# A change to a kernel

A Trainium2 kernel in Tile. Each change is traced through the code before it is run; then its result is given, and at the end why.

## The inputs

From the reference program:

~~~python
D_MODEL = 1024
BATCH = 1
SEQ = 512
DEPTH = 2
D_MIX = D_MODEL
POOL_WIDTH = 256
POOL_WINDOWS = (2, 4, 8, 16)
POOL_GROUP = POOL_WIDTH // len(POOL_WINDOWS)
NSA_HEADS = 8
HEAD_DIM = 64
NSA_WIDTH = NSA_HEADS * HEAD_DIM
NSA_KV_HEADS = 2
NSA_REP = NSA_HEADS // NSA_KV_HEADS
KV_WIDTH = NSA_KV_HEADS * HEAD_DIM
CMP_BLOCK = 32
CMP_STRIDE = 16
CMP_HIDDEN = 128
SLC_BLOCK = 64
SLC_TOP_N = 16
WINDOW = 512
Q_BLOCK = 128
ROPE_THETA = 10000.0
FORCE_BONUS = 1e4
NEG_INF = -1e30
SSM_WIDTH = 256
SSM_GROUP = 16
SSM_GROUPS = SSM_WIDTH // SSM_GROUP
SSM_STATE = 64
DT_MIN = 1e-3
DT_MAX = 1e-1
D_FF = 2816
LN_EPS = 1e-5
ALPHA = (2.0 * DEPTH) ** 0.25
BETA = (8.0 * DEPTH) ** -0.25
IN_COLS = POOL_WIDTH + NSA_WIDTH + 6 * KV_WIDTH + 3 * NSA_HEADS + SSM_WIDTH
SPLITS = (POOL_WIDTH,
          POOL_WIDTH + NSA_WIDTH,
          POOL_WIDTH + NSA_WIDTH + 6 * KV_WIDTH,
          POOL_WIDTH + NSA_WIDTH + 6 * KV_WIDTH + 3 * NSA_HEADS)
~~~

The reference program's inputs, by name, type and shape:

~~~text
x: float32 [1, 512, 1024]
ln_g: float32 [2, 3, 1024]
ln_b: float32 [2, 3, 1024]
ffn1_in: float32 [2, 1024, 5632]
ffn1_out: float32 [2, 2816, 1024]
ffn2_in: float32 [2, 1024, 5632]
ffn2_out: float32 [2, 2816, 1024]
w_in: float32 [2, 1024, 1816]
w_out: float32 [2, 1024, 1024]
pool_w: float32 [2, 4, 64, 64]
pool_scale: float32 [2, 256]
cmp_pe_k: float32 [2, 32, 64]
cmp_pe_v: float32 [2, 32, 64]
cmp_k_w1: float32 [2, 2048, 128]
cmp_k_w2: float32 [2, 128, 64]
cmp_v_w1: float32 [2, 2048, 128]
cmp_v_w2: float32 [2, 128, 64]
ssm_lam_re: float32 [2, 16, 64]
ssm_lam_im: float32 [2, 16, 64]
ssm_log_dt: float32 [2, 16]
ssm_b_re: float32 [2, 16, 64, 16]
ssm_b_im: float32 [2, 16, 64, 16]
ssm_c_re: float32 [2, 16, 16, 64]
ssm_c_im: float32 [2, 16, 16, 64]
ssm_d: float32 [2, 16, 16]
ssm_glu_w: float32 [2, 256, 256]
ssm_glu_b: float32 [2, 256]
~~~

## The kernel

This version passes the check below. Parts that the changes do not touch are left out, as marked.

~~~python
from contextlib import ExitStack
import concourse.bass as bass
import concourse.tile as tile
from concourse import mybir
from concourse._compat import with_exitstack
F32 = mybir.dt.float32
F32R = mybir.dt.float32r
AF = mybir.ActivationFunctionType
ALU = mybir.AluOpType
AX = mybir.AxisListType
PSUM = bass.MemoryType.PSUM
L = 2
SEQ = 512
NT = SEQ // 128
D = 1024
KD = D // 128
FF = 2816
KF = FF // 128
ALPHA = (2.0 * L) ** 0.25
EPS = 1e-5
NEG = -1e30
GELU_C = 0.7978845608028654
GELU_A = 0.044715
EULER = 2.718281828459045
INV_2PI = 0.15915494309189535
MAGIC = 12582912.0
PI2_A = 6.28125
PI2_B = 0.0019340515136718750
PI2_C = 1.2556659146363256e-06
W_SLOT = 1040
CH = 4
NCH = SEQ // CH
CONST_COLS = dict(ident=128, cos=256, sin=256, invw=2, corr=32, row31=1)
MASK_COLS = 256
BLOB_COLS = dict(wp=256, ps=2, gw=512, gb=2,
                 w2k=128, w2v=64, pek=16, pev=16)
PAR_COLS = dict(lr=16, li=16, ldt=16)
def offsets(cols):
    out, at = {}, 0
    for name, n in cols.items():
        out[name] = (at, n)
        at += n
    return out, at
CONST_OFF, CONST_N = offsets(CONST_COLS)
BLOB_OFF, BLOB_N = offsets(BLOB_COLS)
PAR_OFF, PAR_N = offsets(PAR_COLS)
class Weights:
    QUAD = ("x1g", "x1u", "x2g", "x2u", "x4", "x3g", "x3u")
    def __init__(self, nc, stage, split, items, slots):
        self.nc, self.stage, self.split, self.items, self.slots = nc, stage, split, items, slots
        self.loads, self.first = [], []
        for kind, aps in items:
            self.first.append(len(self.loads))
            self.loads += [(ap, n, kind == "raw", i % 2 if kind == "x1g" else 0)
                           for i, (ap, n) in enumerate(aps)]
        self.first.append(len(self.loads))
        self.loaded = {}
        self.n_loaded = 0
        self.ready = {}
        self.n_ready = 0
        self.live = set()
        self.alt = {}
        self.hold = len(items)
        self.raws = self.sums = None
        self.quad = {}
    def load(self, upto):
        while self.n_loaded < min(upto, len(self.loads)):
            i = self.n_loaded
            ap, n, raw, second = self.loads[i]
            if second and self.raws is None:
                break
            self.n_loaded += 1
            if raw:
                continue
            if second:
                t = self.raws.tile([128, 1024], F32, tag="sb", name=f"sb{i}")
            else:
                t = self.stage.tile([128, 1024], F32, tag="st", name=f"st{i}")
            self.nc.sync.dma_start(t[:, :n], ap)
            self.loaded[i] = t
    def parts(self, hi, lo, t):
        self.nc.scalar.activation(hi, t, AF.Copy)
        self.nc.vector.tensor_tensor(lo, t, hi.bitcast(F32), op=ALU.subtract)
    def prep(self):
        nc, i = self.nc, self.n_ready
        kind, aps = self.items[i]
        l0 = self.first[i]
        self.n_ready += 1
        if kind == "raw":
            self.load(l0 + 6)
            t = self.split.tile([128, W_SLOT], F32, tag="wh", name=f"wh{i}")[:, :1024]
            nc.sync.dma_start(t[:, :aps[0][1]], aps[0][0])
            self.live.add(i)
            self.ready[i] = t
            return
        if i in self.alt:
            pool, th, tl = self.alt[i], "u", "u"
            hi, lo = (pool.tile([128, 1024], F32R, tag=g, name=f"{n}{i}") for g, n in ((th, "wh"), (tl, "wl")))
        else:
            self.live.add(i)
            at = slice(0, 1024) if kind == "unit" else slice(W_SLOT - 1024, W_SLOT)
            hi, lo = (self.split.tile([128, W_SLOT], F32R, tag=g, name=f"{g}{i}")[:, at] for g in ("wh", "wl"))
        self.ready[i] = (hi, lo)
        if kind == "unit":
            self.load(l0 + 1)
            t, n = self.loaded.pop(l0), aps[0][1]
            self.parts(hi[:, :n], lo[:, :n], t[:, :n])
            self.load(l0 + 4)
            return
        if kind == "x1g":
            self.load(l0 + 4)
            self.quad = {c: self.loaded.pop(l0 + k) for k, c in enumerate(("ga", "gb", "ua", "ub"))}
        self.quad_item(kind, hi, lo)
        self.load(l0 + 4)
    def quad_item(self, kind, hi, lo):
        ve, po, q = self.nc.vector, self.nc.gpsimd, self.quad
        f, r = slice(0, 512), slice(512, 1024)
        if kind == "x4":
            for h, n in ((f, "gb"), (r, "ub")):
                self.parts(hi[:, h], lo[:, h], q[n][:, r])
            return
        g = kind[2]
        a, b = q[g + "a"], q[g + "b"]
        if kind[:2] == "x1":
            s = self.sums.tile([128, 1024], F32, tag="u", name="sum" + g)
            q[g + "s"] = s
            po.tensor_tensor(s[:, f], b[:, f], b[:, r], op=ALU.add)
            src = a
        elif kind[:2] == "x2":
            src = q[g + "s"]
            ve.tensor_tensor(src[:, r], src[:, f], a[:, f], op=ALU.subtract)
            po.tensor_tensor(b[:, f], a[:, f], b[:, f], op=ALU.subtract)
        else:
            src = b
            ve.tensor_tensor(b[:, r], a[:, r], q[g + "s"][:, r], op=ALU.subtract)
        self.parts(hi, lo, src)
    def pump(self, n=1, full=False):
        for _ in range(n):
            i = self.n_ready
            if i >= min(len(self.items), self.hold):
                break
            if i not in self.alt and len(self.live) >= self.slots - (not full):
                break
            if self.items[i][0] == "x1g" and self.raws is None:
                break
            self.prep()
    def get(self, i):
        while self.n_ready <= i:
            self.prep()
        return self.ready[i]
    def done(self, i, n=1, full=False):
        self.ready.pop(i, None)
        self.live.discard(i)
        self.pump(n, full)
class Trunk:
    def __init__(self, ctx, tc, io, plan):
        self.tc, self.nc, self.io, self.plan = tc, tc.nc, io, plan
        nc = self.nc
        self.const = ctx.enter_context(tc.tile_pool(name="const", bufs=1))
        self.stage = ctx.enter_context(tc.tile_pool(name="stage", bufs=3))
        self.slots = 6
        self.wpool = ctx.enter_context(tc.tile_pool(name="wsplit", bufs=self.slots))
        self.small = ctx.enter_context(tc.tile_pool(name="small", bufs=8))
        self.psum = ctx.enter_context(tc.tile_pool(name="psum", bufs=8, space=PSUM))
        self.n_ps = 0
        self.h = self.const.tile([128, NT, D], F32, name="h")
        prm = ("mag", "cos", "sin", "fr", "fi", "a1r", "a1i", "a2r", "a2i", "a3r", "a3i", "a4r", "a4i")
        self.prm = {n: self.const.tile([128, 16], F32, name="prm_" + n) for n in prm[:2]}
        self.xh = self.const.tile([128, KD, SEQ], F32R, name="xh")
        self.xl = self.const.tile([128, KD, SEQ], F32R, name="xl")
        self.cst = self.const.tile([128, CONST_N], F32, name="cst")
        self.expo = self.const.tile([128, 1], F32, name="expo")
        self.ident_r = self.const.tile([128, 128], F32R, name="ident_r")
        self.mask_r = self.const.tile([128, 128], F32R, name="mask_r")
        self.cmask = self.const.tile([128, NT, 32], F32, name="cmask")
        self.blob = self.const.tile([128, BLOB_N], F32, name="blob")
        self.par = self.const.tile([128, PAR_N], F32, name="par")
        self.bd = self.const.tile([128, 2, 256], F32, name="bd")
        self.hb = self.const.tile([128, 2], F32, name="hb")
        self.prm |= {n: self.const.tile([128, 16], F32, name="prm_" + n) for n in prm[2:]}
        self.unit_at = {}
        self.prepared = False
        self.W = Weights(nc, self.stage, self.wpool, self.weight_items(), self.slots)
    def c(self, name):
        o, n = CONST_OFF[name]
        return self.cst[:, o:o + n]
    def f(self, name):
        o, n = BLOB_OFF[name]
        return self.blob[:, o:o + n]
    def bank(self, name="b"):
        self.n_ps += 1
        return self.psum.tile([128, 512], F32, tag="ps", name=f"{name}{self.n_ps}")
    def weight_items(self):
        io, items = self.io, []
        def add(key, aps, kind="unit"):
            self.unit_at.setdefault(key, len(items))
            items.extend((kind, [(a, a.shape[-1])]) for a in aps)
        for kind, l in self.plan:
            if kind in ("f1", "f2"):
# ... lines 200 to 202 left out
                for j in range(n, KF, 2):
                    at = [io[w_in][l, u] for u in (2 * j, 2 * j + 2, 2 * j + 1, 2 * j + 3)]
                    self.unit_at["quad", kind, l, j] = len(items)
                    items.extend((k, [(a, 1024) for a in at] if k == "x1g" else []) for k in Weights.QUAD)
                self.unit_at["out", kind, l] = len(items)
                add((kind, l), [io[w_out][l, k] for k in range(KF)])
            else:
                key = (kind, l)
                add(key, [io["w_b"][l, u] for u in range(4)] + [io["w_s"][l, u] for u in range(2)]
                    + [io["w_t"][l, u] for u in range(2)])
                add(key, [io["w1k"][l, u] for u in range(2)], "raw")
                add(key, [io["w_c"][l, u, :, :n] for u, n in enumerate((840, 840, 560))])
                add(key, [io["w1v"][l, u] for u in range(2)], "raw")
                add(key, [io["w_a"][l, u] for u in range(4)]
                    + [io["w_out"][l, k] for k in (0, 1, 6, 7, 2, 3, 4, 5)])
        return items
    def start(self):
        nc, io, W = self.nc, self.io, self.W
        st = [W.stage.tile([128, 1024], F32, tag="st", name=f"st{u}") for u in range(2)]
        hi = [W.split.tile([128, W_SLOT], F32R, tag="wh", name=f"wh{u}")[:, :1024] for u in range(2)]
        lo = [W.split.tile([128, W_SLOT], F32R, tag="wl", name=f"wl{u}")[:, :1024] for u in range(2)]
        def parts(h, l, src):
            nc.scalar.activation(h, src, AF.Copy)
            nc.vector.tensor_tensor(l, src, h.bitcast(F32), op=ALU.subtract)
        with self.tc.tile_pool(name="x_in", bufs=8) as xp:
            warm = xp.tile([128, SEQ], mybir.dt.bfloat16, name="warm", bufs=1)
            nc.vector.memset(warm, 0.0)
            ps = self.bank("warm")
            for _ in range(WARM):
                nc.tensor.matmul(ps, lhsT=warm[:, :128], rhs=warm, start=True, stop=True)
            ts = [xp.tile([128, SEQ], F32, tag="xt", name=f"xt{k}") for k in range(KD)]
            def piece(u, c, run):
                if run:
                    parts(hi[u][:, c], lo[u][:, c], st[u][:, c])
                else:
                    nc.sync.dma_start(st[u][:, c], W.loads[u][0][:, c])
            def column(k, run):
                if run:
                    parts(self.xh[:, k], self.xl[:, k], ts[k])
                else:
                    nc.sync.dma_start(ts[k], io["xT"][k])
            a, b = slice(0, 256), slice(256, 1024)
            for run in (False, True):
                piece(0, a, run)
                column(0, run)
                piece(1, a, run)
                column(1, run)
                piece(0, b, run)
                column(2, run)
                piece(1, b, run)
                for k in range(3, KD):
                    column(k, run)
                if not run:
                    W.n_loaded = 2
                    W.load(3)
        for u in range(2):
            W.ready[u] = (hi[u], lo[u])
            W.live.add(u)
        W.n_ready = 2
        nc.gpsimd.memset(self.expo, -0.5)
        nc.gpsimd.memset(self.bd, 0.0)
    def mm3(self, out, ah, al, bh, bl, start, stop, skip=False):
        mm = self.nc.tensor.matmul
        mm(out, lhsT=ah, rhs=bh, start=start, stop=False, skip_group_check=skip)
        mm(out, lhsT=ah, rhs=bl, start=False, stop=False, skip_group_check=skip)
        mm(out, lhsT=al, rhs=bh, start=False, stop=stop, skip_group_check=skip)
    def m_tile(self, u, ps, c0, c1):
        self.m_tiles([u], [ps], c0, c1)
    def m_tiles(self, us, ps, c0, c1):
        ws = [self.W.get(u) for u in us]
        for k in range(KD):
            w = slice(128 * k, 128 * k + 128)
            for (wh, wl), p in zip(ws, ps):
                self.mm3(p[:, c0:c1], wh[:, w], wl[:, w], self.xh[:, k, c0:c1],
                         self.xl[:, k, c0:c1], k == 0, k == KD - 1)
    def norm_a(self, t, ps, scale, eps):
        st = self.norm_stats(t)
        for f in range(2):
            self.norm_sum(t, f, ps, scale)
        for f in range(2):
            self.norm_half(t, f, st)
        return self.norm_end(t, st, eps)
    def norm_stats(self, t):
        return self.small.tile([128, 2, 6], F32, tag="bn", name=f"bn{t}")
    def norm_sum(self, t, f, ps, scale):
        h = self.h[:, t, 512 * f:512 * f + 512]
        self.nc.vector.scalar_tensor_tensor(h, h, scale, ps[f], op0=ALU.mult, op1=ALU.add)
    def norm_half(self, t, f, st):
        self.nc.vector.bn_stats(st[:, f], self.h[:, t, 512 * f:512 * f + 512])
    def norm_end(self, t, st, eps):
        nc = self.nc
        mv = self.small.tile([128, 4], F32, tag="mv", name=f"mv{t}")
        nc.vector.bn_aggr(mv[:, 0:2], st)
        nc.vector.tensor_scalar(mv[:, 2:3], mv[:, 1:2], eps, None, op0=ALU.add)
        nc.gpsimd.tensor_tensor(mv[:, 2:3], mv[:, 2:3], self.expo, op=ALU.pow)
        return mv
    def store(self, t, c):
        self.nc.sync.dma_start(self.io["out"][0, 128 * t:128 * t + 128, c], self.h[:, t, c])
    def norm_b(self, t, mv, c=slice(0, D)):
        nc, h = self.nc, self.h[:, t, c]
        nc.vector.scalar_tensor_tensor(h, h, mv[:, 0:1], self.g[:, c], op0=ALU.subtract, op1=ALU.mult)
        nc.vector.scalar_tensor_tensor(h, h, mv[:, 2:3], self.b[:, c], op0=ALU.mult, op1=ALU.add)
        if self.last:
            self.store(t, c)
    def norm_c(self, t, mv, c):
        nc, po, h = self.nc, self.nc.gpsimd, self.h[:, t, c]
        po.tensor_tensor(mv[:, 3:4], mv[:, 0:1], mv[:, 2:3], op=ALU.mult)
        po.tensor_scalar(mv[:, 3:4], mv[:, 3:4], -1.0, None, op0=ALU.mult)
        nc.scalar.activation(h, h, AF.Identity, scale=mv[:, 2:3], bias=mv[:, 3:4])
        po.tensor_tensor(h, h, self.g[:, c], op=ALU.mult)
        po.tensor_tensor(h, h, self.b[:, c], op=ALU.add)
        self.store(t, c)
    def to_xt(self, t):
        nc = self.nc
        ident = self.c("ident")
        q = slice(128 * t, 128 * t + 128)
        for f in range(2):
            ps = self.bank("tx")
# ... lines 321 to 327 left out
    def load_gb(self, g, b, l, i):
        nc, io = self.nc, self.io
        self.g, self.b = g, b
        nc.sync.dma_start(self.g, io["ln_g"][l, i].partition_broadcast(128))
        nc.sync.dma_start(self.b, io["ln_b"][l, i].partition_broadcast(128))
    def tail_and_head(self, tail, ps, scale, eps, nxt):
        W, last = self.W, self.last
        def norm(t):
            self.norm_b(t, self.norm_a(t, ps[t], scale, eps))
# ... lines 337 to 340 left out
        if last:
            mv = self.norm_a(2, ps[2], scale, eps)
            self.norm_c(2, mv, slice(CUT, D))
            st = self.norm_stats(3)
            for f in range(2):
# ... lines 346 to 348 left out
                if f == 0:
                    self.norm_b(2, mv, slice(0, CUT))
            mv = self.norm_end(3, st, eps)
            for f in range(2):
                self.norm_b(3, mv, slice(512 * f, 512 * f + 512))
            return None
        self.to_xt(0)
# ... lines 356 to 362 left out
        if nxt[0] == "mix":
            hp = [self.bank("b") for _ in range(2)]
            for t in range(2):
                for k, _ in enumerate(self.tokens(u0, 512, 2, t, hp[t])):
                    if k == XT_AT[t]:
                        self.to_xt(2 + t)
            W.pump(2, full=True)
            return hp
        hp = [self.bank("hd") for _ in range(4)]
        for i in range(4):
            self.m_tile(u0 + i, hp[i], 0, 256)
            if i in (1, 2):
                self.to_xt(1 + i)
        W.pump(2, full=True)
        for i in range(4):
            self.m_tile(u0 + i, hp[i], 256, 512)
        return hp
    def project(self, lhs, u0, ks, tail_ks, ps, prefetch=None):
        W, mm = self.W, self.nc.tensor.matmul
        first = ks[0] if ks else tail_ks[0]
        def one(t, k, u, last, fs=(0, 1)):
            ah, al = lhs(k)
            wh, wl = W.get(u)
            q = slice(128 * t, 128 * t + 128)
            for a, w, end in ((ah, wh, False), (ah, wl, False), (al, wh, last)):
                for f in fs:
                    mm(ps[t][f], lhsT=a[:, q], rhs=w[:, 512 * f:512 * f + 512],
                       start=(k == first and a is ah and w is wh), stop=end)
        for i, k in enumerate(ks):
            if prefetch:
                prefetch(i)
            for t in range(NT):
                one(t, k, u0 + i, False)
            W.done(u0 + i, 2 if len(ks) - i <= 6 else 1)
        if prefetch:
            prefetch(len(ks))
        u1 = u0 + len(ks)
        def tail(t, i0, i1, fs=(0, 1)):
            for i in range(i0, i1):
                one(t, tail_ks[i], u1 + i, i == len(tail_ks) - 1, fs)
        return tail
    def ffn(self, kind, l, head, nxt):
        nc, W, u0 = self.nc, self.W, self.unit_at[kind, l]
# ... lines 406 to 408 left out
        with ExitStack() as c:
            ap = c.enter_context(self.tc.tile_pool(name="act", bufs=12 if with_quads else 13))
            e = ExitStack()
            if with_quads:
                tp = e.enter_context(self.tc.tile_pool(name="quads", bufs=1, side="right"))
                W.raws = e.enter_context(self.tc.tile_pool(name="raws", bufs=2, side="right"))
                W.sums = ap
                op = e.enter_context(self.tc.tile_pool(name="outs", bufs=2, side="right"))
            else:
                gb = c.enter_context(self.tc.tile_pool(name="gb", bufs=1))
            for k in range(KF - TAIL, KF):
                W.alt[uo + k] = ap
            acts = []
            first = head is None
            def finish_pair(j, g, u):
                if j % 2 == 0:
                    acts.append(ap.tile([128, 2, SEQ], F32, tag="u", name=f"a{j}"))
                a = acts[-1][:, j % 2]
                nc.scalar.activation(a, g, AF.Silu)
                nc.vector.tensor_tensor(a, a, u, op=ALU.mult)
            steps = iter(())
            if kind == "f1":
                self.s5_ctx = ExitStack()
                self.s5p = self.s5_ctx.enter_context(self.tc.tile_pool(
                    name="s5p", bufs=1, side="right", reuse_waits="tile"))
                steps = self.extras(l, ap)
            if with_quads:
                xs = self.x_sums(tp, ap)
            for j in range(QUADS_FROM if with_quads else KF):
                u = u0 + 2 * j
                if head is not None and j < 2:
                    g, p = head[2 * j], head[2 * j + 1]
                    W.done(u)
                    W.done(u + 1)
                elif head is None and j == 0:
                    g, p = self.bank("g"), self.bank("u")
                    self.m_tiles([u, u + 1], [g, p], 0, SEQ)
# ... lines 446 to 454 left out
                if j == 8:
                    self.load_gb(*(gb.tile([128, D], F32, name=n) for n in ("ln_g", "ln_b")), l, ln_i)
                if first and j == 2:
                    nc.sync.dma_start(self.cst, self.io["const"])
                    nc.sync.dma_start(self.par, self.io["par"])
                if first and 4 <= j < 4 + NT:
                    t = j - 4
                    nc.sync.dma_start(self.h[:, t], self.io["x"][128 * t:128 * t + 128])
                if j >= 3 if first else j >= 1:
                    next(steps, None)
            if with_quads:
                late = None
# ... lines 467 to 469 left out
                e.close()
                W.raws = None
                pp = c.enter_context(self.tc.tile_pool(name="parts", bufs=3, side="right"))
                gb = c.enter_context(self.tc.tile_pool(name="gb", bufs=1, side="right"))
                self.load_gb(*(gb.tile([128, D], F32, name=n) for n in ("ln_g", "ln_b")), l, ln_i)
# ... lines 475 to 477 left out
            def split(k):
                if k >= KF or k in parts:
                    return
                p = pp.tile([128, 2, SEQ], F32R, tag="u", name=f"ap{k}")
                a = acts[k // 2][:, k % 2]
                nc.scalar.activation(p[:, 0], a, AF.Copy)
                nc.vector.tensor_tensor(p[:, 1], a, p[:, 0].bitcast(F32), op=ALU.subtract)
                parts[k] = (p[:, 0], p[:, 1])
            def prefetch(i):
                for k in range(i, min(i + 2, KF)):
                    split(k)
                if i == KF - TAIL:
                    for k in range(KF - TAIL, KF):
                        split(k)
            ps = [[self.bank("o") for _ in range(2)] for _ in range(NT)]
            tail = self.project(lambda k: parts[k], uo, list(range(KF - TAIL)),
                                list(range(KF - TAIL, KF)), ps, prefetch)
            return self.tail_and_head(tail, ps, 2.0 * ALPHA, 4.0 * EPS, nxt)
    def x_sums(self, pool, ap):
        nc, ve, po = self.nc, self.nc.vector, self.nc.gpsimd
        th, tl = (pool.tile([128, 4, 4, 256], F32R, name=n) for n in ("th", "tl"))
        pool.tile([128, 56], F32, name="pad")
        def x(i, j):
            s = slice(4 * i - 4, 4 * i), slice(256 * j - 256, 256 * j)
            return self.xh[:, s[0], s[1]], self.xl[:, s[0], s[1]]
        def f(a):
            return a.bitcast(F32)
        t1, t2, t3, t4, d1, d3 = (ap.tile([128, 4, 256], F32, tag="u", name=n)
                                  for n in ("t1", "t2", "t3", "t4", "d1", "d3"))
        x11, x12, x21, x22 = x(1, 1), x(1, 2), x(2, 1), x(2, 2)
        def sub(eng, o, a, b):
            eng.tensor_tensor(o, a, b, op=ALU.subtract)
        def add(eng, o, a, b):
            eng.tensor_tensor(o, a, b, op=ALU.add)
        def split(i, t):
            nc.scalar.activation(th[:, i], t, AF.Copy)
            sub(ve, tl[:, i], t, f(th[:, i]))
# ... lines 515 to 518 left out
        add(ve, t1, t1, d1)
        split(0, t1)
        sub(ve, t2, f(x22[0]), t1)
        add(ve, t2, t2, f(x22[1]))
        add(po, t3, t3, d3)
        split(1, t2)
        sub(ve, t4, t2, f(x21[0]))
        sub(ve, t4, t4, f(x21[1]))
        split(3, t4)
        split(2, t3)
        t = [(th[:, i], tl[:, i]) for i in range(4)]
        return {1: x11, 2: x21, 3: x22, 4: t[3], 5: t[0], 6: t[1], 7: t[2]}
    def quad(self, u, xs, ap, op, acts, before):
        nc, ve, W = self.nc, self.nc.vector, self.W
        at = {n: u + i for i, n in enumerate(Weights.QUAD)}
        ba, bb, bc, bd = (self.bank(n) for n in ("qa", "qb", "qc", "qd"))
        def product(i, bank, item, half, start):
            xh, xl = xs[i]
            for g in range(2):
                n = item if item == "x4" else item + "gu"[g]
                wh, wl = W.get(at[n])
                o = bank[:, 256 * g:256 * g + 256]
                for k in range(4):
                    w = slice(512 * (g if item == "x4" else half) + 128 * k,
                              512 * (g if item == "x4" else half) + 128 * k + 128)
                    first, last = start and k == 0 and g == 0, k == 3 and g == 1
                    self.mm3(o, wh[:, w], wl[:, w], xh[:, k], xl[:, k], first, last, not start)
                if (i, item) in ((6, "x2"), (2, "x1"), (3, "x3")) or (item == "x4" and g == 1):
                    W.done(at[n], full=True)
        vw = op.tile([128, 2, SEQ], F32, tag="vw", name="vw")
        u2 = op.tile([128, SEQ], F32, tag="u2", name="u2")
# ... lines 550 to 562 left out
        def after():
            a = ap.tile([128, 2, SEQ], F32, tag="u", name="aq")
# ... lines 565 to 568 left out
            ve.tensor_tensor(u2, u2, bc, op=ALU.add)
            g, p = slice(0, 256), slice(256, 512)
            nc.scalar.activation(a[:, 0, g], ba[:, g], AF.Silu)
            nc.scalar.activation(a[:, 1].rearrange("p (i n) -> p i n", i=2), vw[:, :, g], AF.Silu)
# ... lines 573 to 578 left out
    def extras(self, l, ap):
        if ("mix", l) not in self.plan:
            return
        nc, ve, po = self.nc, self.nc.vector, self.nc.gpsimd
        nc.sync.dma_start(self.blob, self.io["blob"][l])
        if not self.prepared:
            self.prepared = True
            mk = ap.tile([128, MASK_COLS], F32, tag="u", name="mk")
# ... lines 587 to 594 left out
    def s5_matrices(self, l, ap):
        nc, ve, po = self.nc, self.nc.vector, self.nc.gpsimd
        s8 = slice(8 * l, 8 * l + 8)
        prm = {n: t[:, s8] for n, t in self.prm.items()}
        sp = self.s5p
        self.er, self.ei, self.gr, self.gi, self.tm, self.tabc, self.tabs = (
            sp.tile([128, 8, 128], F32, name=n) for n in ("er", "ei", "gr", "gi", "tm", "tabc", "tabs"))
        def slot(name):
            return ap.tile([128, 8, 128], F32, tag="u", name=name)
        def cmul(outr, outi, xr, xi, yr, yi, t):
            po.tensor_tensor(outr, xr, yr, op=ALU.mult)
            po.tensor_tensor(t, xi, yi, op=ALU.mult)
            po.tensor_tensor(outr, outr, t, op=ALU.subtract)
            po.tensor_tensor(outi, xr, yi, op=ALU.mult)
            po.tensor_tensor(t, xi, yr, op=ALU.mult)
            po.tensor_tensor(outi, outi, t, op=ALU.add)
        raw = slot("s5raw").rearrange("p a b -> p (a b)")
        nc.sync.dma_start(raw, self.io["s5raw"][l])
        br, bi, cr, ci = (raw[:, 256 * i:256 * i + 256].rearrange("p (j g c) -> p j g c", j=8, g=2)
                          for i in range(4))
        dm = slot("s5d").rearrange("p a b -> p (a b)")[:, :256]
        nc.sync.dma_start(dm, self.io["s5d"][l])
        def wide(a):
            return a.unsqueeze(2).unsqueeze(3).to_broadcast([128, 8, 2, 16])
# ... lines 619 to 622 left out
        def sub(m, s):
            return m.rearrange("p j (g s c) -> p j g s c", g=2, s=CH)[:, :, :, s]
# ... lines 625 to 635 left out
        for j in range(8):
# ... lines 637 to 639 left out
            nc.tensor.matmul(o, lhsT=ebi[:, j], rhs=nfci[:, j].rearrange("p g c -> p (g c)"),
                             start=False, stop=True)
            if j % 2 and j < 7:
                yield
        kks = slot("s5kk").rearrange("p a b -> p (a b)")[:, :256]
# ... lines 645 to 670 left out
        while n < NCH:
            lo, hi = slice(0, n), slice(n, 2 * n)
            cn = tc[:, :, n - 1:n].to_broadcast([128, 8, n])
            sn = ts[:, :, n - 1:n].to_broadcast([128, 8, n])
            cmul(tc[:, :, hi], ts[:, :, hi], tc[:, :, lo], ts[:, :, lo], cn, sn, tmp[:, :, :n])
            n *= 2
    def s5_params(self, ap):
        nc, ve, po = self.nc, self.nc.vector, self.nc.gpsimd
        P = {n: self.par[:, o:o + m] for n, (o, m) in PAR_OFF.items()}
        lr, li, ldt = P["lr"], P["li"], P["ldt"]
        wk = ap.tile([128, 32, 16], F32, tag="u", name="s5p")
        used = [0]
        def tmp():
            used[0] += 1
            return wk[:, used[0] - 1]
        def tt(a, b, op, out=None):
            out = tmp() if out is None else out
            ve.tensor_tensor(out, a, b, op=op)
            return out
        def ts(a, s1, op0, s2=None, op1=None, out=None):
            out = tmp() if out is None else out
            if op1 is None:
                ve.tensor_scalar(out, a, s1, None, op0=op0)
            else:
                ve.tensor_scalar(out, a, s1, s2, op0=op0, op1=op1)
            return out
        def stt(a, s, b, op0, op1, out=None):
            out = tmp() if out is None else out
            ve.scalar_tensor_tensor(out, a, s, b, op0=op0, op1=op1)
            return out
# ... lines 701 to 734 left out
        def cmul(outr, outi, xr, xi, yr, yi):
            tt(xr, yr, ALU.mult, out=x)
            tt(xi, yi, ALU.mult, out=y)
            tt(x, y, ALU.subtract, out=x)
            tt(xr, yi, ALU.mult, out=y)
            tt(xi, yr, ALU.mult, out=outi)
            tt(y, outi, ALU.add, out=outi)
            ve.tensor_copy(outr, x)
# ... lines 743 to 751 left out
    def tokens(self, u0, n, per, t, ps, pump=1):
        q = slice(128 * t, 128 * t + 128)
        for k in range(KD):
            wh, wl = self.W.get(u0 + k // per)
            c = slice(n * (k % per), n * (k % per) + n)
            self.mm3(ps, self.xh[:, k, q], self.xl[:, k, q], wh[:, c], wl[:, c],
                     k == 0, k == KD - 1)
            if t == NT - 1 and (k % per == per - 1 or k == KD - 1):
                self.W.done(u0 + k // per, pump)
            yield
# ... lines 762 to 779 left out
    def pair_t(self, ps, col, src):
        self.nc.tensor.transpose(ps[:, col:col + 128], src.rearrange("p r d -> p (r d)"),
                                 self.c("ident"))
    def k_parts(self, ps, t):
        nc, q = self.nc, slice(128 * t, 128 * t + 128)
        p4 = ps.rearrange("p (b q) -> p b q", b=4)
        nc.scalar.activation(self.kh[:, :, q], p4, AF.Copy)
        nc.vector.tensor_tensor(self.kl[:, :, q], p4, self.kh[:, :, q].bitcast(F32), op=ALU.subtract)
    def q_parts(self, ps, t):
        nc = self.nc
        p3 = ps.rearrange("p (j q) -> p j q", q=128)
        dst = self.qs[t].rearrange("p (j i) q -> p i j q", i=2)
        r = slice(0, 64), slice(64, 128)
        for i in range(2):
            nc.scalar.activation(dst[r[i], i], p3[r[i]], AF.Copy, scale=0.125)
            nc.vector.scalar_tensor_tensor(dst[r[1 - i], i], p3[r[i]], 0.125, dst[r[i], i].bitcast(F32),
                                           op0=ALU.mult, op1=ALU.subtract)
    def c_parts(self, kd, ps, t):
        a, s = 128 * t, 1 if t == 0 else 0
        for g in range(2):
            src = ps[64 * g:64 * g + 64, :128]
            self.nc.scalar.activation(kd[0:64, g, a:a + 128], src, AF.Copy)
            self.nc.scalar.activation(kd[64:128, g, a + s - 1:a + 127], src[:, s:128], AF.Copy)
    def compress_1(self, kd, w1, ps, col):
        for m in range(16):
            self.nc.tensor.matmul(ps[:, col:col + 93], lhsT=w1[m // 8][:, 128 * (m % 8):128 * (m % 8) + 128],
                                  rhs=kd[:, :, 2 * m:2 * m + 481:16],
                                  start=m == 0, stop=m == 15)
    def compress_2(self, pool, hid):
        nc, ve = self.nc, self.nc.vector
        x = pool.tile([128, 2, 62], F32, tag="cx", name="cx")
        w = pool.tile([128, 2, 62], F32, tag="cw", name="cw")
        bias = pool.tile([128, 2], F32, tag="cb", name="cb")
        gl = pool.tile([128, 2, 2, 32], F32, tag="cg", name="cg")
# ... lines 814 to 825 left out
    def gelu_arg(self, x, w):
        nc, ve = self.nc, self.nc.vector
        ve.tensor_tensor(w, x, x, op=ALU.mult)
        ve.tensor_scalar(w, w, GELU_A, 1.0, op0=ALU.mult, op1=ALU.add)
        ve.tensor_tensor(w, w, x, op=ALU.mult)
        nc.scalar.activation(w, w, AF.Tanh, scale=GELU_C)
# ... lines 832 to 842 left out
        hi, lo = self.kc[:, :, 0], self.kc[:, :, 1]
        nc.scalar.activation(hi, k3, AF.Copy, scale=0.5)
        nc.vector.scalar_tensor_tensor(lo, k3, 0.5, hi.bitcast(F32), op0=ALU.mult, op1=ALU.subtract)
# ... lines 846 to 850 left out
    def pool_in(self, hp):
        u = self.slot("pool").rearrange("p (g t) -> p g t", g=2)
        self.nc.gpsimd.memset(u[:, :, 0:16], 0.0)
        for g in range(2):
            self.nc.scalar.activation(u[:, g, 16:528], hp[g], AF.Copy)
        return u
# ... lines 857 to 872 left out
    def pool_out(self, b):
        nc = self.nc
        for g in range(2):
            ps = self.bank("po")
            nc.tensor.matmul(ps, lhsT=self.f("wp")[:, 128 * g:128 * g + 128], rhs=b[:, g, 16:528],
                             start=True, stop=True)
            sc = self.f("ps")[:, g:g + 1]
            nc.scalar.activation(self.xh[:, g], ps, AF.Copy, scale=sc)
            nc.vector.scalar_tensor_tensor(self.xl[:, g], ps, sc, self.xh[:, g].bitcast(F32),
                                           op0=ALU.mult, op1=ALU.subtract)
# ... lines 883 to 885 left out
        def tiles(name):
            return self.slot(name)[:, :1024].rearrange("p (j m) -> p j m", j=8)
        def flat(x):
            return x.rearrange("p j m -> p (j m)")
# ... lines 890 to 917 left out
        hr, hi = tiles("s5hr"), tiles("s5hi")
# ... lines 919 to 988 left out
    def attention(self, pool, ready, fill):
# ... lines 990 to 992 left out
        PC, O, S, P, PT = {}, {}, {}, {}, {}
        def cmp_scores(t):
# ... lines 995 to 999 left out
            st = self.small.tile([128, 3, 8], F32, tag="cst", name=f"cst{t}")
            p = pool.tile([128, 8, 32], F32, tag="pc", name=f"pc{t}")
            s3 = pool.tile([128, 8, 32], F32, tag="sc", name=f"sc{t}", bufs=1)
# ... lines 1003 to 1014 left out
        def cmp_trans(t):
            p = PC[t].rearrange("p h c -> p (h c)")
            ps = self.bank("ct")
            for g in range(2):
                nc.tensor.transpose(ps[:, 128 * g:128 * g + 128], p[:, 128 * g:128 * g + 128], ident)
            pt = pool.tile([128, 2, 128], F32, tag="pct", name=f"pct{t}")
            nc.scalar.activation(pt.rearrange("p g q -> p (g q)"), ps[:, :256], AF.Copy)
            PC[t] = pt
        def scores(x):
            t, hp, b = x
            q, n, g = slice(128 * t, 128 * t + 128), 128 * t + 128, hp // 2
            nm = self.small.tile([128, 2], F32, tag="nm", name="nm")
            sm = self.small.tile([128, 2], F32, tag="sum", name="sum")
            p = pool.tile([128, 2, SEQ], F32, tag="p", name="p", bufs=LAG)
            hs = [2 * hp, 2 * hp + 1]
            on_pe = t < MASK_PE
            if t == 0:
# ... lines 1032 to 1035 left out
                s3 = pool.tile([128, 2, 128], F32, tag="s0", name="s0")
# ... lines 1037 to 1076 left out
        def scale(x):
            t, hp, b = x
            n = 128 * t + 128
            p, sm = P[x]
            ve.reciprocal(sm, sm)
            c = 3 * 2 * hp + 1 + b
            ve.tensor_scalar(p[:, 0, :n], p[:, 0, :n], sm[:, 0:1], gt[:, t, c:c + 1],
                             op0=ALU.mult, op1=ALU.mult)
            nc.gpsimd.tensor_tensor(sm[:, 1:2], sm[:, 1:2], gt[:, t, c + 3:c + 4], op=ALU.mult)
            nc.gpsimd.tensor_tensor(p[:, 1, :n], p[:, 1, :n], sm[:, 1:2].to_broadcast([128, n]),
                                    op=ALU.mult)
        def trans(x):
            t, hp, b = x
            n = 128 * t + 128
            p, _ = P.pop(x)
            pt = pool.tile([128, 2, SEQ], F32, tag="pt", name="pt")
            for i in range(2):
                ps = self.bank("pt")
                for k in range(t + 1):
                    nc.tensor.transpose(ps[:, 128 * k:128 * k + 128], p[:, i, 128 * k:128 * k + 128], ident)
                nc.scalar.activation(pt[:, i, :n], ps[:, :n], AF.Copy)
            PT[x] = pt
        def values(x):
            t, hp, b = x
            g, q = hp // 2, slice(128 * t, 128 * t + 128)
            if hp == 0 and b == 0:
                O[t] = self.bank("o")
            o = O[t][:, 128 * hp:128 * hp + 128]
            if b == 0:
                mm(o, lhsT=self.bd[:, g, 128 * (hp % 2):128 * (hp % 2) + 128], rhs=PC[t][:, g],
                   start=True, stop=False)
            pt = PT.pop(x)
            for k in range(t + 1):
                for i in range(2):
                    mm(o[64 * i:64 * i + 64], lhsT=self.v[:, b, k, 64 * g:64 * g + 64],
                       rhs=pt[:, i, 128 * k:128 * k + 128], start=False,
                       stop=b == 1 and k == t, tile_position=(0, 64 * i))
            if hp == 3 and b == 1:
                o3 = O[t].rearrange("p (h q) -> p h q", q=128)
                nc.scalar.activation(self.xh[:, 2:6, q], o3, AF.Copy)
                ve.tensor_tensor(self.xl[:, 2:6, q], o3, self.xh[:, 2:6, q].bitcast(F32),
                                 op=ALU.subtract)
# ... lines 1119 to 1135 left out
    def mixer(self, l, head, nxt):
        nc, W, tc, io = self.nc, self.W, self.tc, self.io
        u0 = self.unit_at["mix", l]
        with ExitStack() as c:
            mp = c.enter_context(tc.tile_pool(name="mix", bufs=1, reuse_waits="tile"))
            u4 = c.enter_context(tc.tile_pool(name="u4", bufs=8, reuse_waits="tile"))
            self.slot = lambda name: u4.tile([128, 1056], F32, tag="u", name=name)
            self.kk = mp.tile([128, 4, 2, SEQ], F32R, name="kk")
            self.kh, self.kl = self.kk[:, :, 0], self.kk[:, :, 1]
            self.v = mp.tile([128, 2, NT, 128], F32, name="v")
            self.kc = mp.tile([128, 2, 2, 32], F32R, name="kc")
            self.gt = mp.tile([128, NT, 32], F32, name="gt")[:, :, :24]
# ... lines 1148 to 1152 left out
            def bg(n):
                for _ in range(n):
                    next(steps, None)
            late = []
            def flush():
                while late:
                    late.pop(0)[1]()
            def q_t(a, t):
                self.qs[t] = mp.tile([128, 8, 128], F32R, tag="qs", name=f"qs{t}", bufs=2)
                ps = self.bank("qt")
                for j in range(4):
                    self.pair_t(ps, 128 * j, a[:, 2 * j:2 * j + 2])
                self.q_parts(ps, t)
            def a_tile(t):
                ps = self.bank("a")
                yield from self.tokens(ua, 512, 2, t, ps, pump=0)
                a, _ = self.rope(ps, 8, 8, t, nc.gpsimd)
                late.append([4, lambda: q_t(a, t)])
            def granules():
                for t in range(1, NT):
                    yield from a_tile(t)
                self.projected = True
            rest = granules()
            def fill(n=1):
                for _ in range(n):
                    next(rest, None)
                    if late:
                        late[0][0] -= 1
                        if late[0][0] <= 0:
                            late.pop(0)[1]()
            with ExitStack() as e:
                p1 = e.enter_context(tc.tile_pool(name="early", bufs=1))
                kd = {}
                def new_kd(n, eng):
                    kd[n] = p1.tile([128, 3, SEQ], F32, tag="kd", name=f"kd{n}")
                    eng.memset(kd[n][:, 2], 0.0)
                    eng.tensor_copy(kd[n][:, 2, 0:32:2], self.f("pe" + n))
                    eng.memset(kd[n][64:128, :, 511:512], 0.0)
                def k_t(a, r, t):
                    ps = self.bank("kt")
                    for i in range(4):
                        self.pair_t(ps, 128 * i, r[:, i])
                    self.k_parts(ps, t)
                    c_t("k", a[:, :2], t)
                def c_t(n, a, t):
                    ps = self.bank("ct")
                    self.pair_t(ps, 0, a)
                    self.c_parts(kd[n], ps, t)
                def b_end(t, ps):
                    a, r = self.rope(ps, 6, 2, t, nc.vector)
                    nc.scalar.activation(self.v[:, 0, t], ps[:, 384:512], AF.Copy)
                    late.append([0, lambda: k_t(a, r, t)])
# ... lines 1205 to 1209 left out
                def u_rows(i):
                    ps = self.bank("s")
                    self.m_tile(us + i, ps, 0, SEQ)
                    W.done(us + i)
                    nc.scalar.activation(ut[:, i], ps.rearrange("p (m s) -> p s m", s=CH), AF.Copy)
                def u_tokens(i):
                    ps = self.bank("ut")
                    for s in range(CH):
                        nc.tensor.transpose(ps[:, 128 * s:128 * s + 128], ut[:, i, s], self.c("ident"))
                    nc.scalar.activation(
                        utok.rearrange("p (g s c) -> p s g c", g=16, s=CH)[:, :, 8 * i:8 * i + 8],
                        ps.rearrange("p (s g c) -> p s g c", s=CH, g=8), AF.Copy)
# ... lines 1222 to 1245 left out
                for t in range(NT):
# ... lines 1247 to 1256 left out
                    vc = p1.tile([128, 2, 64], F32, tag="vc", name=f"vc{t}", bufs=2)
# ... lines 1258 to 1277 left out
            ap = at.enter_context(tc.tile_pool(name="attn", bufs=2, side="right", reuse_waits="tile"))
            def ready(t):
                while t not in self.qs:
                    fill()
            def during(s):
                fill()
                if s >= 14 and self.projected and pooled:
                    self.pool_out(pooled.pop())
                if s >= 24:
                    W.pump()
                bg(1)
# ... lines 1289 to 1292 left out
            tail = c.enter_context(tc.tile_pool(name="tail", bufs=8, side="right", reuse_waits="tile"))
# ... lines 1294 to 1302 left out
    def run(self):
        self.start()
        head = None
        for i, (kind, l) in enumerate(self.plan):
            nxt = self.plan[i + 1] if i + 1 < len(self.plan) else None
            self.last = nxt is None
            head = self.ffn(kind, l, head, nxt) if kind != "mix" else self.mixer(l, head, nxt)
TAIL = 4
CUT = 640
MASK_PE, LAG = 2, 4
WARM = 8
QUADS_FROM = 4
XT_AT = 7, 5
PLAN = [(k, l) for l in range(L) for k in ("f1", "mix", "f2")]
@with_exitstack
def trunk_kernel(ctx, tc, io, plan=PLAN):
    Trunk(ctx, tc, io, plan).run()
def host_layout(inputs):
# ... lines 1321 to 1328 left out
    def m_tiles(w, starts):
        w = w.reshape(L, KD, 128, -1)
        t = np.stack([w[:, :, :, s:s + 128] for s in starts], 1)
        return t.transpose(0, 1, 3, 2, 4).reshape(L, len(starts), 128, D)
# ... lines 1333 to 1339 left out
    def kv(i):
        return wk[..., 768 + 128 * i:896 + 128 * i]
# ... lines 1342 to 1350 left out
    def put(name, v):
        o, n = CONST_OFF[name]
        cst[:, o:o + n] = v.reshape(128, n)
# ... lines 1354 to 1375 left out
    def field(name):
        o, n = BLOB_OFF[name]
        return blob[:, :, o:o + n]
    raw = np.zeros((L, 4, 2, 64, 8, 2, 16), f32)
# ... lines 1380 to 1410 left out
def kernel(**inputs):
# ... lines 1412 to 1417 left out
    for name, v in host_layout(inputs).items():
        arrays[f"in_{name}"] = v
        io[name] = nc.dram_tensor(f"in_{name}", v.shape, _mybir.dt.from_np(v.dtype),
                                  kind="ExternalInput").ap()
    io["out"] = nc.dram_tensor("out", (1, SEQ, D), F32, kind="ExternalOutput").ap()
# ... lines 1423 to 1427 left out
~~~

## The check

Each version is built for the chip and then run in the instruction-level simulator with its race detector on. The run must end, and the outputs must be finite and agree with the reference within bounds. A version can fail by a data race, a semaphore race, a deadlock, NaN or inf, wrong values, a read of memory that it has not written, or a refusal by the build. The simulator fills memory that was never written with NaN and refuses most reads of bytes that still belong to an earlier tile. Tile gives a tile its slot at its first write; tiles of one tag take their slots in the order in which the code first writes them, while other ready work may be reordered; a deadlock over slots is found when the kernel is built.

## Change 1, to the kernel above

~~~diff
--- before.py
+++ after.py
@@ -27,7 +27,7 @@
 PI2_A = 6.28125
 PI2_B = 0.0019340515136718750
 PI2_C = 1.2556659146363256e-06
-W_SLOT = 1040
+SHIFT = 16
 CH = 4
 NCH = SEQ // CH
 CONST_COLS = dict(ident=128, cos=256, sin=256, invw=2, corr=32, row31=1)
@@ -58,7 +58,10 @@
         self.n_loaded = 0
         self.ready = {}
         self.n_ready = 0
-        self.live = set()
+        self.ring = split.tile([128, 2048 * (slots - 1) + SHIFT], F32R, name="ring")
+        self.live = {}
+        self.extra = {}
+        self.freed = [0] * slots
         self.alt = {}
         self.hold = len(items)
         self.raws = self.sums = None
@@ -78,6 +81,29 @@
                 t = self.stage.tile([128, 1024], F32, tag="st", name=f"st{i}")
             self.nc.sync.dma_start(t[:, :n], ap)
             self.loaded[i] = t
+    def place(self, kind):
+        if kind == "raw":
+            return next((g for g in ("wh", "wl") if g not in self.extra), None)
+        o = 0 if kind == "unit" else SHIFT
+        for s in sorted(range(self.slots - (o > 0)), key=lambda s: self.freed[s]):
+            a = 2048 * s + o
+            if s == self.slots - 1:
+                if not self.extra:
+                    return "both"
+            elif all(b + 2048 <= a or a + 2048 <= b for b in self.live.values()):
+                return a
+        return None
+    def take(self, i, a):
+        if a in ("wh", "wl"):
+            self.extra[a] = i
+            return self.split.tile([128, 1024], F32, tag=a, name=f"{a}{i}")
+        if a == "both":
+            self.extra = {g: i for g in ("wh", "wl")}
+            return tuple(self.split.tile([128, 1024], F32R, tag=g, name=f"{g}{i}") for g in self.extra)
+        self.live[i] = a
+        return self.ring[:, a:a + 1024], self.ring[:, a + 1024:a + 2048]
+    def held(self):
+        return len(self.live) + len(set(self.extra.values()))
     def parts(self, hi, lo, t):
         self.nc.scalar.activation(hi, t, AF.Copy)
         self.nc.vector.tensor_tensor(lo, t, hi.bitcast(F32), op=ALU.subtract)
@@ -88,18 +114,15 @@
         self.n_ready += 1
         if kind == "raw":
             self.load(l0 + 6)
-            t = self.split.tile([128, W_SLOT], F32, tag="wh", name=f"wh{i}")[:, :1024]
+            t = self.take(i, self.place(kind))
             nc.sync.dma_start(t[:, :aps[0][1]], aps[0][0])
-            self.live.add(i)
             self.ready[i] = t
             return
         if i in self.alt:
             pool, th, tl = self.alt[i], "u", "u"
             hi, lo = (pool.tile([128, 1024], F32R, tag=g, name=f"{n}{i}") for g, n in ((th, "wh"), (tl, "wl")))
         else:
-            self.live.add(i)
-            at = slice(0, 1024) if kind == "unit" else slice(W_SLOT - 1024, W_SLOT)
-            hi, lo = (self.split.tile([128, W_SLOT], F32R, tag=g, name=f"{g}{i}")[:, at] for g in ("wh", "wl"))
+            hi, lo = self.take(i, self.place(kind))
         self.ready[i] = (hi, lo)
         if kind == "unit":
             self.load(l0 + 1)
@@ -139,9 +162,10 @@
             i = self.n_ready
             if i >= min(len(self.items), self.hold):
                 break
-            if i not in self.alt and len(self.live) >= self.slots - (not full):
+            if i not in self.alt and self.held() >= self.slots - (not full):
                 break
-            if self.items[i][0] == "x1g" and self.raws is None:
+            kind = self.items[i][0]
+            if kind == "x1g" and self.raws is None or i not in self.alt and self.place(kind) is None:
                 break
             self.prep()
     def get(self, i):
@@ -150,7 +174,12 @@
         return self.ready[i]
     def done(self, i, n=1, full=False):
         self.ready.pop(i, None)
-        self.live.discard(i)
+        a = self.live.pop(i, None)
+        if a is not None:
+            self.freed[a // 2048] = i + 1
+        if i in self.extra.values():
+            self.extra = {g: n for g, n in self.extra.items() if n != i}
+            self.freed[-1] = i + 1
         self.pump(n, full)
 class Trunk:
     def __init__(self, ctx, tc, io, plan):
@@ -159,8 +188,8 @@
         self.const = ctx.enter_context(tc.tile_pool(name="const", bufs=1))
         self.stage = ctx.enter_context(tc.tile_pool(name="stage", bufs=3))
         self.slots = 6
-        self.wpool = ctx.enter_context(tc.tile_pool(name="wsplit", bufs=self.slots))
-        self.small = ctx.enter_context(tc.tile_pool(name="small", bufs=8))
+        self.wpool = ctx.enter_context(tc.tile_pool(name="wsplit", bufs=1))
+        self.small = ctx.enter_context(tc.tile_pool(name="small", bufs=7))
         self.psum = ctx.enter_context(tc.tile_pool(name="psum", bufs=8, space=PSUM))
         self.n_ps = 0
         self.h = self.const.tile([128, NT, D], F32, name="h")
@@ -219,8 +248,7 @@
     def start(self):
         nc, io, W = self.nc, self.io, self.W
         st = [W.stage.tile([128, 1024], F32, tag="st", name=f"st{u}") for u in range(2)]
-        hi = [W.split.tile([128, W_SLOT], F32R, tag="wh", name=f"wh{u}")[:, :1024] for u in range(2)]
-        lo = [W.split.tile([128, W_SLOT], F32R, tag="wl", name=f"wl{u}")[:, :1024] for u in range(2)]
+        hi, lo = zip(*(W.take(u, W.place("unit")) for u in range(2)))
         def parts(h, l, src):
             nc.scalar.activation(h, src, AF.Copy)
             nc.vector.tensor_tensor(l, src, h.bitcast(F32), op=ALU.subtract)
@@ -257,7 +285,6 @@
                     W.load(3)
         for u in range(2):
             W.ready[u] = (hi[u], lo[u])
-            W.live.add(u)
         W.n_ready = 2
         nc.gpsimd.memset(self.expo, -0.5)
         nc.gpsimd.memset(self.bd, 0.0)
~~~

### Trace

1. The diff, hunk by hunk.
 - `W_SLOT = 1040` becomes `SHIFT = 16`.
 - `Weights.__init__` adds one F32R tile `ring` of 2048·5+16 = 10256 columns. `live` becomes a dict, and `extra` and `freed` are new.
 - New methods: `place` picks a column offset or a tag, `take` hands out the operand, `held` counts.
 - `prep`: raw items and split items come from `take(i, self.place(kind))`.
 - `pump`: limit on `held()`, and a new break when `place` gives None.
 - `done`: frees a ring offset or the extra tags, and records `freed`.
 - Pools: `wsplit` goes from 6 bufs to 1, `small` from 8 to 7.
 - `start`: the first two units come from `take`, and its `W.live.add(u)` goes.

2. Space. Before, two tags of 6 × 1040 × 4 B = 49920 B. Now the ring is 41024 B and `wh` and `wl` add 4096 B each, 49216 B in all. `small` also shrinks. Every changed pool is smaller, so no new refusal for space follows.

3. Names and shapes. `split` is a constructor argument and `slots` is 6, so `ring` exists before `start`. In `start`, `W.place("unit")` sees `freed` all zero and nothing live: s = 0 gives a = 0. The second call finds a = 0 live; s = 0 fails `b + 2048 <= a`, s = 1 gives 2048. `zip(*...)` gives `hi` = (0:1024, 2048:3072) and `lo` = (1024:2048, 3072:4096). `hi[u][:, c]` is a further slice, as it was on the old `[:, :1024]` view. `take` itself records live, so the removed `live.add` is covered.

4. Does any new operand break a rule? The ring is F32R in SBUF. Its writers are ScalarE and VectorE, its reader is TensorE, and the offsets are multiples of 4 bytes. The Trainium skill asks that an operand start at a multiple of its element size, which holds. Raw tiles are F32 and share tags with F32R tiles of equal size. The lo half lies at partition 0 like the hi half. Legal.

5. Are two live items able to overlap? A unit at slot s covers [2048s, 2048s+2048). An x item covers [2048s+16, 2048s+2064), so it touches unit slot s+1. The test `b + 2048 <= a or a + 2048 <= b` runs over all live offsets and sees that. The last x position is s = 4: 8208+2048 = 10256, exactly the ring's end. The last unit ends at 10240. In bounds.

6. Does reuse of ring bytes now need ordering that slots used to give? The ring is one tile, so a later write and an earlier read of the same bytes are ordered as WAR from the access history in program order. What must hold is that every read is emitted before `done`. In `project`, `W.done(u0 + i, ...)` follows the loop over all t. In `tokens` it comes at `t == NT - 1`, after that k's matmuls. In `u_rows`, `self.m_tile(us + i, ps, 0, SEQ)` precedes `W.done(us + i)`. In `ffn`, the head units are done after `tail_and_head` emitted both halves. In `quad`, `done` follows the product's k loop, and a later `W.get` of a finished item would hit a popped `ready` key even in the old code. The visible uses are ordered. The done of raw units is in unprinted lines.

7. `prep` called from `get` has no guard: with `place` None, `take` would reach `a + 1024` on None and stop the build. When can that happen? `get(i)` preps only while `n_ready <= i`, and preparation is in item order. So the live set then holds only items below i that are not done.

8. Units, first trips: units 0 and 1 hold 0 and 2048. With nothing else live, four more fit: 4096, 6144, 8192, and slot 5, which returns "both" while `extra` is empty. Six places, matching `held() >= self.slots - (not full)` with `full=True`. In `tail_and_head` the next head needs four units, then `W.pump(2, full=True)` makes six. The four tail items are in `alt` for the FFN (`W.alt[uo + k] = ap`), hence outside the ring.

9. Units to quads. `x1g` waits for `self.raws`. While units remain at, say, 2048 and 4096, an x item cannot go to s = 0, 1 or 2; `pump` skips to another s or breaks. By the first quad the eight units of j = 0..3 should be done (their code is partly left out in `ffn`), so the ring is clear for `get`.

10. Quads. X items have five places, the old code six. Does a quad need more? At `get` of an item, the live set is this quad's earlier unfinished items. With x1g, x1u, x2g and x2u together that is 4; adding x4 makes 5, still within the ring. `(6, "x2")` and `(2, "x1")` release those pairs. The order of products is in the left-out part of `quad`, so it cannot be fully settled; an order keeping x1, x2, x4 and an x3 item alive at once would exceed five. All x items share one phase, so no fragmentation arises among them.

11. Quads to out units. The first unit with a live x at s−1 or s is refused by the overlap test, and `pump` breaks or takes slot 5. `get(uo)` in `project` comes when all seven items of the last quad are done, so a place exists. Then each `project` step holds one needed unit plus pumped ones.

12. Mixer raws. A raw needs "wh" or "wl"; a unit in "both" blocks it. In the six-unit state b0..b3, s0, s1, one of them holds "both". `pump` then breaks at the raw as long as a unit holds "both". `get(raw)` fails only if an unfinished lower item holds "both". Items are listed b, s, t, raw, c, raw, a, out. The k compression needs `kd` for all four t, and the v compression needs the c tokens for all t, whose units are done at t = 3. Two raws at once take both tags, and units then keep the five ring places. The exact point of the raw `get` relative to the two `w_t` units is in unprinted lines; for these the list order agrees with use order.

13. Bookkeeping. In `done`, `self.freed[a // 2048]` for a = 2048s+16 gives s. The comprehension's own `n` does not change the argument `n` passed to `pump`. `take` for "both" sets `extra` first and then builds tiles over its keys wh, wl. `held` counts "both" once through `set`. Items in `alt` skip `place` through `i not in self.alt and ...`. All consistent.

14. Tag waits. A new `wh` tile waits for release of the previous one, and its place was free only after `done`, that is after earlier reads by step 6. So the slot wait points backward in the program. The staging calls `load(l0 + 4)` and `load(l0 + 6)` are unchanged, leaving at most three `st` tiles outstanding: after popping l0, loads l0+1 to l0+3.

15. `small` at 7. Printed tags: `bn` and `mv` have at most four token tiles in a tail; `cst` is one per t, four in a pass. `nm` and `sum` follow `p`, whose bufs are LAG = 4, so about five are outstanding. None printed holds eight. Tags in left-out lines cannot be counted.

16. Partial units of 840 or 560 columns write `hi[:, :n]`, and `tokens` reads n·per columns: 280·3 = 840, 280·2 = 560. No stale ring columns are read.

17. Weighing. No printed line leads to a failure. The riskiest access is a split write into ring bytes just freed by a neighbour of the other phase. It is closed by the overlap test in `place` together with `done` standing after the last matmul. What remains is an unguarded `get` with no place, or a `small` tag with eight tiles live; both depend on left-out lines. The forecast is that the version will pass.

Verdict before the run: it passes the check (chance of passing: 76 in 100).

### Result

The version passed the check.

## Why change 1 passed

A near version was refused by the build:

~~~text
ValueError: only gpsimd can initiate dmas that cast (dtypes that differ, or float32r to float32r), but attempted to cast in_=AP(tensor=DRamTensorHandle(name='in_w1k', shape=VecI64([2, 2, 128, 1024]), dtype=dt.float32, base_partition=0, manual_sbuf_range=None, manual_base_name=None, donated_from=None), offset=0, ap=[[1024, 128], [1, 1024]], const_val=None, runtime_checks=(), dep_tracking_offset=None) to out=AP(tensor=Tile(name='ring_95', shape=VecI64([128, 12304]), dtype=dt.float32r, base_partition=0, manual_sbuf_range=None, manual_base_name=None, donated_from=None), offset=6144, ap=[[12304, 128], [1, 1024]], const_val=None, runtime_checks=(), dep_tracking_offset=None)
[cut]
~~~

From that version to this one (the hunks that bear on the fault; 3 others are left out):

~~~diff
--- before.py
+++ after.py
@@ -59,6 +59,7 @@
         self.ready = {}
         self.n_ready = 0
-        self.ring = split.tile([128, 2048 * slots + SHIFT], F32R, name="ring")
+        self.ring = split.tile([128, 2048 * (slots - 1) + SHIFT], F32R, name="ring")
         self.live = {}
+        self.extra = {}
         self.freed = [0] * slots
         self.alt = {}
@@ -82,13 +83,26 @@
             self.loaded[i] = t
     def place(self, kind):
-        o = 0 if kind in ("unit", "raw") else SHIFT
-        for s in sorted(range(self.slots), key=lambda s: self.freed[s]):
+        if kind == "raw":
+            return next((g for g in ("wh", "wl") if g not in self.extra), None)
+        o = 0 if kind == "unit" else SHIFT
+        for s in sorted(range(self.slots - (o > 0)), key=lambda s: self.freed[s]):
             a = 2048 * s + o
-            if all(b + 2048 <= a or a + 2048 <= b for b in self.live.values()):
+            if s == self.slots - 1:
+                if not self.extra:
+                    return "both"
+            elif all(b + 2048 <= a or a + 2048 <= b for b in self.live.values()):
                 return a
         return None
     def take(self, i, a):
+        if a in ("wh", "wl"):
+            self.extra[a] = i
+            return self.split.tile([128, 1024], F32, tag=a, name=f"{a}{i}")
+        if a == "both":
+            self.extra = {g: i for g in ("wh", "wl")}
+            return tuple(self.split.tile([128, 1024], F32R, tag=g, name=f"{g}{i}") for g in self.extra)
         self.live[i] = a
         return self.ring[:, a:a + 1024], self.ring[:, a + 1024:a + 2048]
+    def held(self):
+        return len(self.live) + len(set(self.extra.values()))
     def parts(self, hi, lo, t):
         self.nc.scalar.activation(hi, t, AF.Copy)
@@ -101,5 +115,5 @@
         if kind == "raw":
             self.load(l0 + 6)
-            t = self.take(i, self.place(kind))[0]
+            t = self.take(i, self.place(kind))
             nc.sync.dma_start(t[:, :aps[0][1]], aps[0][0])
             self.ready[i] = t
~~~

The easiest break was the raw items. They are loaded by `nc.sync.dma_start(t[:, :aps[0][1]], aps[0][0])` from float32 DRAM, while the new ring is F32R. The near version took a raw's bytes from the ring, `t = self.take(i, self.place(kind))[0]`, and the build refused it: "only gpsimd can initiate dmas that cast (dtypes that differ, or float32r to float32r)", naming `in_w1k` as source and the `ring` tile of dtype float32r as destination.

Here `place` returns "wh" or "wl" for a raw, and `take` answers with `self.split.tile([128, 1024], F32, tag=a, ...)`, so both sides of the DMA are float32. The deciding rule stands in the message; the Trainium skill's DMA page agrees that a float32r destination always casts and that casts need GpSimd.

The two tags cost one ring position, so the ring shrinks to `2048 * (slots - 1) + SHIFT` = 10256 columns. The sixth unit position becomes "both", given only `if not self.extra`. Ring reuse stays sound: `b + 2048 <= a or a + 2048 <= b` refuses any overlap with a live item, and the printed `done` calls follow the last matmul that reads the item.

On a chip. No chip run of this version is shown, and a pass in the simulator leaves that open.

The trace in hindsight. The forecast was right, but step 4 passed the deciding spot with half the check: "Raw tiles are F32 and share tags with F32R tiles of equal size" is true, yet it tested engines and alignment and never the DMA's dtypes. The rule that a DMA from `nc.sync` may not cast is missing, so the refusal that the near version met was not closed.

Step 5's overlap test and step 6's order of `done` are sound for the printed uses.

Step 14 is false where it says "at most three `st` tiles outstanding". The two `w1v` raws call `load(l0 + 6)`, so that loads for the four `w_a` units and the first `w_out` unit, five `st` tiles, have been issued before any of them is split, and `x1u` issues the next quad's `ga` and `ua` while the current pair is still held, four in all. These calls are unchanged, and the surplus loads wait for a slot.

Step 12 is false where it says that `get(raw)` fails "only if an unfinished lower item holds "both"": two unfinished raws that hold "wh" and "wl" also make `place` return None.

Step 4 names TensorE as the ring's only reader, but `parts` also has VectorE read `hi.bitcast(F32)`; its finding that the access is legal stands.

Steps 10, 12 and 15 rested on left-out lines (product order, the raw `get`, `small` users). The pass settles for this build that `get` met no missing place and that `small` at 7 deadlocked nowhere. Step 17's riskiest access was the ring overlap; the near version's run showed another one.

To carry over. When separate tiles are merged into one buffer of a single dtype, check every DMA that writes into it: a float32r destination counts as a cast, which only a DMA issued from GpSimd may do.
